# A change to a kernel

A Trainium2 kernel in raw Bass. Each change is traced through the code before it is run; then its result is given, and at the end why.

## The inputs

From the reference program:

~~~python
D_MODEL = 1024
BATCH = 1
SEQ = 1024
DEPTH = 1
N_MIXERS = 3
CHUNK = 64
Q_BLOCK = 128
RMS_EPS = 1e-6
LN_EPS = 1e-5
CONV_WIDTH = D_MODEL
CONV_K = 31
FOX_HEAD_DIM = 64
FOX_HEADS = D_MODEL // FOX_HEAD_DIM
FOX_WIDTH = FOX_HEADS * FOX_HEAD_DIM
SSM_WIDTH = D_MODEL
SSM_GROUP = 16
SSM_GROUPS = SSM_WIDTH // SSM_GROUP
SSM_STATE = 64
DT_MIN = 1e-3
DT_MAX = 1e-1
N_CONV_LAYERS = len(range(0, DEPTH, N_MIXERS))
N_FOX_LAYERS = len(range(1, DEPTH, N_MIXERS))
N_SSM_LAYERS = len(range(2, DEPTH, N_MIXERS))
kernel_name = "interleaved_conv_fox_s5_trunk"
~~~

The reference program's inputs, by name, type and shape:

~~~text
x: float32 [1, 1024, 1024]
norm_g: float32 [1, 1024]
a_w_in: float32 [1, 1024, 3072]
a_conv_w: float32 [1, 31, 1024]
a_conv_b: float32 [1, 1024]
a_ln_g: float32 [1, 1024]
a_ln_b: float32 [1, 1024]
a_w_out: float32 [1, 1024, 1024]
b_w_in: float32 [0, 1024, 4112]
b_f_bias: float32 [0, 16]
b_q_norm: float32 [0, 64]
b_k_norm: float32 [0, 64]
b_w_out: float32 [0, 1024, 1024]
c_w_in: float32 [0, 1024, 2048]
c_log_dt: float32 [0, 64]
c_a_re: float32 [0, 64, 64]
c_a_im: float32 [0, 64, 64]
c_b_re: float32 [0, 64, 64, 16]
c_b_im: float32 [0, 64, 64, 16]
c_c_re: float32 [0, 64, 16, 64]
c_c_im: float32 [0, 64, 16, 64]
c_d: float32 [0, 1024]
c_w_glu: float32 [0, 1024, 1024]
c_b_glu: float32 [0, 1024]
c_w_out: float32 [0, 1024, 1024]
~~~

## The kernel

This version passes the check below. Parts that the changes do not touch are left out, as marked.

~~~python
from contextlib import ExitStack
import concourse.bass as bass
from concourse import mybir
F32 = mybir.dt.float32
F32R = mybir.dt.float32r
ALU = mybir.AluOpType
ACT = mybir.ActivationFunctionType
P = 128
HALF = 512
RMS_EPS = 1e-6
LN_EPS = 1e-5
STAGES = [("ab", 0), ("ab", 1), ("ab", 2), ("ab", 3), ("ab", 4), ("ab", 5), ("ab", 6), ("ab", 7),
# ... lines 13 to 15 left out
CHAINS = ("odd", "before", "sum")
ROUNDS = [(chain, k) for k in range(1, 16) for chain in CHAINS if (chain, k) != ("before", 15)]
SUM_LAG = 2
LAGGED = [(chain, k - SUM_LAG * (chain == "sum")) for k in range(1, 16 + SUM_LAG) for chain in CHAINS
          if 0 < k - SUM_LAG * (chain == "sum") < 15 + (chain != "before")]
LAGGED.insert(LAGGED.index(("odd", 15)) + 2, ("y_odd", 0))
# ... lines 22 to 25 left out
                   (13, 0): [(3, 0), (3, 1)],
                   (16, 0): [(5, 0), (5, 1)],
                   (18, 1): [(6, 0), (6, 1)],
                   (20, 0): [(4, 0), (4, 1)]}
# ... lines 30 to 37 stand in the diff
            14: (161, 161, 177), 15: (177, 184, 190), 16: (190, 190, 208), 17: (208, 208, 225),
            18: (225, 225, 243), 19: (243, 243, 262), 20: (262, 262, 268), 21: (268, 268, 268),
            22: (268, 268, 268), 23: (268, 268, 268)}
FIRSTS_BY = {2: (0, 3), 3: (0, 3), 4: (3, 3), 5: (3, 3),
# ... lines 42 to 62 left out
CK = 4
# ... lines 64 to 70 left out
W_OP = {op: n + 1 for n, op in enumerate(W_OPS)}
W_IN_A = (1, 2, 4, 6)
W_PAUSES = {("lo", 2, 0): 2 * CK, ("21-", 3, 0): 4 * CK, ("12-11", 5, 0): 5 * CK, ("lo", 6, 0): 7 * CK}
CONTINUES = {3: 2, 4: 0, 6: 5}
ADDS = (("11",), ("11",), ("22",), ("21",), ("21", "12", "22"), ("22",), ("12",))
POSTS = [(b, part, q) for b in range(7) for q in range(4 + (b == 6))
         for part in (("22", "12") if (b, q) == (5, 3) else ADDS[b])]
POST = {post: n + 1 for n, post in enumerate(POSTS)}
EARLIER_ADD = {(b, part, q): max([i for i in range(b) if (i, part, min(q, 3)) in POST], default=None)
               for b, part, q in POSTS}
FIRST_PIECES = ((0, 0), (1, 0), (0, 1), (1, 1))
# ... lines 82 to 85 left out
def gated_conv_layer(nc, x, x_t, w_in, w_out, per_channel, identity, out):
    T, D = x.shape
    NT, KC = T // P, D // P
    HT = (per_channel.shape[1] // KC - 4) // 2
    PAD = HT - 1
    NH = T // HALF
    TPH = HALF // P
    UNITS = [m for kind, j in STAGES for m in ([("b", j), ("a", j)] if kind == "ab" else [("g", j)])]
    NU = len(UNITS)
# ... lines 95 to 98 left out
    STEP = {step: n + 1 for n, step in enumerate(STEPS)}
    STEP_END = {j: STEP[j, "y_even", 0] for j in VECTOR_TILES}
    FIRSTS = [(j, chain) for j in VECTOR_TILES for chain in CHAINS if (j, chain) != (SHARED_TILE, "before")]
    FIRST = {first: n + 1 for n, first in enumerate(FIRSTS)}
    SUMS = [(j, *step) for j in POOL_TILES for step in [*ROUNDS, ("less", 0), ("y_odd", 0), ("y_even", 0)]]
    SUMS += [(SHARED_TILE, "before", k) for k in range(1, HT - 1)]
    SUM = {step: n + 1 for n, step in enumerate(SUMS)}
# ... lines 106 to 109 left out
    PRODUCT = {product: n + 1 for n, product in enumerate(PRODUCTS)}
    PRODUCT_END = {j: PRODUCT[j, "sum", HT - 1] for j in POOL_TILES}
# ... lines 112 to 114 left out
    with ctx:
        def sb(name, shape, dt=F32, into=ctx):
            return into.enter_context(nc.sbuf_tensor(name, shape, dt))
        def sem(name):
            return ctx.enter_context(nc.semaphore(name))
        nat = sb("nat", [P, NT, D])
        x_hi = sb("x_hi", [P, KC, T], F32R)
        x_lo = sb("x_lo", [P, KC, T], F32R)
        sgate = sb("sgate", [P, KC, T])
        raw = sb("raw", [P, 2, KC * P])
        chan = sb("chan", [P, KC * (2 * HT + 4)])
        ident = sb("ident", [P, P])
        ones = sb("ones", [P, P])
        mean_sq = sb("mean_sq", [P, NT])
        rms = sb("rms", [P, NT])
        half_neg = sb("half_neg", [P, NT])
        stats = sb("stats", [P, NT, KC // 2, 6])
# ... lines 132 to 138 stand in the diff
        w_odd = chan[:, KC * HT:2 * KC * HT].rearrange("p (j k) -> p j k", k=HT)
        conv_b, ln_g, ln_b, norm_g = (
            chan[:, KC * (2 * HT + i):KC * (2 * HT + i + 1)] for i in range(4))
        sig = sb("sig", [P, 2, HALF])
        first = ExitStack()
        with first:
            w_hi = sb("w_hi", [P, 3, KC, P], F32R, first)
            w_lo = sb("w_lo", [P, 3, KC, P], F32R, first)
            u = sb("u", [P, 4, 3, PAD + HALF], F32, first)
            prod = sb("prod", [P, 4, HALF], F32, first)
            rows = sb("rows", [P, NT, 2 * P], F32, first)
            odd_sum = sb("odd_sum", [P, HALF], F32, first)
            pool_before = sb("pool_before", [P, 1 + HALF], F32, first)
            pconv = sb("pconv", [P, 2, HALF], F32, first)
        wb = {}
        for slot in (3, 0, 1, 2):
            if slot == 0:
                sb("wb_gap", [P, 2 * KC * P])
            wb[slot] = [sb(f"wb_{part}{slot}", [P, CK, HALF], F32R) for part in ("hi", "lo")]
        raw_late = sb("raw_late", [P, KC * P])
        acc = ctx.enter_context(nc.psum_tensor("acc", [P, 4, HALF], F32))
        mm = ctx.enter_context(nc.psum_tensor("mm", [P, 4, HALF], F32))
# ... lines 161 to 163 left out
        xt_in = [[sem(f"xt_in{h}{k}") for k in range(KC)] for h in range(NH)]
        x_in = [sem(f"x_in{t}") for t in range(NT)]
        raw_in = [sem(f"raw_in{i}") for i in range(2)]
        x_sq_in = [sem(f"x_sq_in{t}") for t in range(NT)]
        sumsq_ready = sem("sumsq_ready")
        ones_ready = sem("ones_ready")
        diag_ready = [sem(f"diag_ready{h}") for h in range(NH)]
# ... lines 171 to 198 left out
        ct_ready = sem("ct_ready")
        ct_copied = sem("ct_copied")
        stats_ready = sem("stats_ready")
# ... lines 202 to 211 stand in the diff
        v_ready = sem("v_ready")
        vhi_ready = sem("vhi_ready")
        vlo_ready = sem("vlo_ready")
# ... lines 215 to 219 left out
        post_done = sem("post_done")
        y_out = sem("y_out")
        def half_order(m):
            return HALF_ORDER.get(m, (0, 1))
        PASSES = [(0, 1), (1, 1), (0, 0), (1, 0), (2, 0), (3, 0), (2, 1), (3, 1)]
        PASSES += [(m, h) for m in range(4, NU) for h in half_order(m)]
        JOBS = []
        for m, h in PASSES:
            JOBS += [("unit", m, h)]
            JOBS += MID_TRANSPOSES.get((m, h), [])
            JOBS += [("conv", *jh) for jh in CONV_TRANSPOSES.get((m, h), [])]
        TURN = {job: n % 4 for n, job in enumerate(JOBS)}
        LATE = [("unit", m, h) for m, h in PASSES if m >= NU - 2]
        for n, job in enumerate(LATE):
            TURN[job] = TURN[LATE[n % 2]]
        GATED = [("gated", k, h) for h in range(NH) for k in range(KC)]
        FREE = [bank for bank in range(4) if bank not in (TURN[LATE[0]], TURN[LATE[1]])]
        for n, job in enumerate(GATED):
            TURN[job] = FREE[n % 2]
        BANK, EARLIER, LAST = TURN, {}, {}
        for job in JOBS + GATED:
            EARLIER[job] = LAST.get(BANK[job])
            LAST[BANK[job]] = job
# ... lines 243 to 252 stand in the diff
        def by_parity(columns):
            return columns.rearrange("p (s q) -> p s q", s=2)
        def y_part(j, parity):
# ... lines 256 to 262 stand in the diff
                return raw[:, "ba".index(which), :]
            return raw_late[:] if which == "b" else sig[:].rearrange("p s n -> p (s n)")
        def w_source(b, i):
            return w_raw("a" if b in W_IN_A else "b", i)
        def w_pair(b, i):
            return [part[:, 2 * i:2 * i + 2, :].rearrange("p k n -> p (k n)") for part in wb[b % 4]]
# ... lines 269 to 271 left out
        def v_pair(b, k):
            k0, h = V_SLOT[b]
            return x_hi[:, k0 + k, half(h)], x_lo[:, k0 + k, half(h)]
        def product_bank(b, q):
            if b == 6 and q >= TPH - 1:
                return acc[:, q % TPH, 0:HALF // 2]
            return acc[:, q, :] if b in (0, 4) else mm[:, ALT[q], :]
        def continued(b, q):
            return CONTINUES.get(b) if (b, q) not in ((6, TPH - 1), (6, TPH)) else None
        def piece_columns(b, q):
            if b == 6 and q >= TPH - 1:
                return slice(HALF // 2 * (q - TPH + 1), HALF // 2 * (q - TPH + 2))
            return slice(0, HALF)
        def product_count(b, q):
            return TPH * b + q + 1
        def vsum_count(b, k):
            return CK * V_SUM[b] + k + 1
        def out_part(part, t, cols=slice(0, HALF)):
            row, n = TPH * (part[0] == "2") + t, int(part[1]) - 1
            return nat[:, row, n * HALF + cols.start:n * HALF + cols.stop]
        def bank(job):
            return mm[:, BANK[job], :]
        def release(job):
            what, n, h = job
            if what == "unit":
                kind, j = UNITS[n]
                if kind == "b" and (j, h) in RAW_ORDER:
                    return sig_scaled, 3 * RAW_ORDER.index((j, h)) + 1
                if kind == "b":
                    return sig_ready, arrival(j, h) - len(RAW_ORDER)
                if kind == "a":
                    return u_ready, arrival(j, h)
                return g_read, NH * j + h + 1
            if what == "conv":
                return ct_copied, CT[n, h]
            return v_ready, KC * h + n + 1
        def wait_bank(pe, job):
            if EARLIER[job]:
                pe.wait_ge(*release(EARLIER[job]))
        def arrival(j, h):
            return NH * j + 1 + half_order(UNITS.index(("a", j))).index(h)
        def col_order(h, k):
            return KC * (1 - h) + k
        def rms_count(t):
            return ROW_ORDER.index(t) + 1 if t >= TPH else TPH + 1
# ... lines 317 to 349 left out
        def _(sp):
# ... lines 351 to 357 left out
            def load_first_weights(i):
                m, part = FIRST_PIECES[i]
# ... lines 360 to 366 left out
            sp.dma_start(ident[:], identity).then_inc(ident_in, 16)
# ... lines 368 to 385 left out
            def load_w_out(which, i, n, kp):
                sp.dma_start(w_raw(which, i).rearrange("p (k n) -> p k n", k=2),
                             w_out[n, 2 * kp + i]).then_inc(wo_in["ab".index(which)][i], 16)
# ... lines 389 to 392 left out
            def store(part, t, cols=slice(0, HALF)):
                row, n = TPH * (part[0] == "2") + t, int(part[1]) - 1
                sp.dma_start(out[row * P:(row + 1) * P, n * HALF + cols.start:n * HALF + cols.stop],
                             out_part(part, t, cols)).then_inc(y_out, 16)
            sp.wait_ge(wlo_ready, NU - 4)
            load_w_out("b", 0, 0, 0)
            sp.wait_ge(wlo_ready, NU - 3)
# ... lines 400 to 424 left out
            for q in range(TPH):
                sp.wait_ge(post_done, POST[1, "11", q])
# ... lines 427 to 430 left out
            for q in range(TPH):
                sp.wait_ge(post_done, POST[4, "21", q])
                store("21", q)
            for q in range(TPH):
                sp.wait_ge(post_done, POST[5, "22", q])
                store("22", q)
            for q in range(TPH + 1):
                sp.wait_ge(post_done, POST[6, "12", q])
                store("12", min(q, TPH - 1), piece_columns(6, q))
            sp.wait_ge(y_out, 16 * (NH * NT + 1))
        @block.tensor
        def _(pe):
            def spread_rms(h):
                for i in range(TPH):
                    pe.wait_ge(diag_ready[h], i + 1)
                    ins = nc.tensor.matmul(rms_spread(h)[:, i * P:(i + 1) * P], ones[:], diag(h, i), start=True, stop=True)
                ins.then_inc(rms_all_ready, 1)
            def unit_terms(m, h, k):
                for i, (w, xx) in enumerate(terms(w_hi, w_lo, x_hi, x_lo)):
                    ins = nc.tensor.matmul(bank(("unit", m, h)), w[:, m % 3, k, :], xx[:, k, half(h)],
                                           start=(k == 0 and i == 0), stop=(k == KC - 1 and i == 2))
                if k == KC - 1:
                    ins.then_inc(unit_ready[UNITS[m][0]], 1)
            def raw_term(m, h, k, i):
                piece = FIRST_PIECES.index((m, k // (KC // 2))) + 1
# ... lines 456 to 459 left out
                elif i == 1:
                    pe.wait_ge(xlo_raw, col_order(h, k) + 1)
                elif h == 1:
# ... lines 463 to 466 left out
            def project_raw(h):
# ... lines 468 to 470 left out
                for k in range(2 if h == 1 else 0, KC):
                    for m in range(2):
                        for i in range(3):
                            ins = raw_term(m, h, k, i)
                        if k == KC - 1:
                            ins.then_inc(unit_ready[UNITS[m][0]], 1)
                    if (h, k) == SPREAD_AT[1]:
                        spread_rms(1)
            def transpose_middle(m, h):
                for _, j, of in MID_TRANSPOSES.get((m, h), ()):
                    transpose_conv(j, of)
            def project(m, h):
# ... lines 483 to 487 left out
                for k in range(KC):
                    if k == KC // 2:
                        transpose_middle(m, h)
                    if (m, h) in ((2, 1), (4, 0)):
# ... lines 492 to 499 stand in the diff
                if j in STEP_END:
                    pe.wait_ge(steps_done, STEP_END[j])
                else:
                    pe.wait_ge(sums_done, SUM_END[j])
                for i in range(TPH):
                    start = Q * h + P * (i % 2)
# ... lines 506 to 520 stand in the diff
                for i, (v, w) in enumerate(terms(x_hi, x_lo, *wb[b % 4])):
                    ins = nc.tensor.matmul(product_bank(b, q), v[:, k0 + k, rows], w[:, k, piece_columns(b, q)],
                                           start=(k == 0 and i == 0 and continued(b, q) is None),
                                           stop=(k == CK - 1 and i == 2),
                                           skip_group_check=continued(b, q) is not None)
                if k == CK - 1:
                    ins.then_inc(product_ready, 1)
            def wait_operands(b, k):
                pe.wait_ge(vlo_ready, CK * b + k + 1)
                pe.wait_ge(wb_done, W_OP["lo", b, k // 2])
# ... lines 531 to 539 stand in the diff
                        earlier = 4 if q == TPH or (b, q) == (6, TPH - 1) else {2: 1, 3: 2, 4: 0, 5: 3, 6: 5}[b]
                        pe.wait_ge(post_done, POST[earlier, ADDS[earlier][-1], q % TPH])
                    for k in range(CK):
                        if q == 0:
                            wait_operands(b, k)
                        product_terms(b, q, k)
            pe.wait_ge(ones_ready, 1)
            for _ in range(WARM_UPS):
# ... lines 548 to 550 left out
            for m, h in PASSES[4:]:
                project(m, h)
                for jh in CONV_TRANSPOSES.get((m, h), []):
# ... lines 554 to 557 left out
        def _(act):
# ... lines 559 to 563 left out
            def split_raw(h, k):
                act.wait_ge(xt_in[h][k], 16)
                nc.scalar.activation(x_hi[:, k, half(h)], nat[:, k, half(h)], ACT.Copy,
                                     scale=norm_g[:, k:k + 1]).then_inc(xhi_raw, 1)
            def split_first(i):
                m, part = FIRST_PIECES[i]
                act.wait_ge(w_first_in[i], 16)
                nc.scalar.activation(w_hi[:, m, first_ks(part), :].rearrange("p k n -> p (k n)"),
                                     raw[:, m, first_columns(part)], ACT.Copy).then_inc(w_first_hi, 1)
            def rms_diagonal(t):
                act.wait_ge(ident_in, 16)
                act.wait_ge(rms_ready, rms_count(t))
                nc.scalar.activation(diag(t // TPH, t % TPH), ident[:], ACT.Copy,
                                     scale=rms[:, t:t + 1]).then_inc(diag_ready[t // TPH], 1)
            def copy_rms(h):
                act.wait_ge(rms_all_ready, NH - h)
                nc.scalar.activation(pconv[:, h, :], rms_spread(h), ACT.Copy).then_inc(rms_copied, 1)
# ... lines 581 to 584 left out
            def split_x(h, k):
                act.wait_ge(hn_ready, col_order(h, k) + 1)
                act.wait_ge(unit_ready["a"], arrival(1 - h, h))
                nc.scalar.activation(x_hi[:, k, half(h)], nat[:, k, half(h)], ACT.Copy).then_inc(xhi_ready, 1)
            def split_w(m):
# ... lines 590 to 592 left out
                nc.scalar.activation(w_hi[:, m % 3, :, :].rearrange("p k n -> p (k n)"), raw[:, m % 2, :],
                                     ACT.Copy).then_inc(whi_ready, 1)
            def count_used(m):
                kind, _ = UNITS[m]
                act.wait_ge(unit_ready[kind], NH * nth(kind, m))
            def read_unit(m, h):
                kind, j = UNITS[m]
                act.wait_ge(unit_ready[kind], arrival(j, h) if kind == "b" else NH * (nth(kind, m) - 1) + h + 1)
# ... lines 601 to 607 left out
            def first_tap(n):
                j, chain = FIRSTS[n]
                act.wait_ge(u_ready, NH * (j + 1))
# ... lines 611 to 613 left out
                if 2 <= use < 4:
                    act.wait_ge(hn_ready, NH * KC)
                elif use >= 4:
                    i, c = divmod(use - 4, len(CHAINS))
                    act.wait_ge(steps_done, last_step_on(VECTOR_TILES[i], CHAINS[c]))
                nc.scalar.activation(chain_bank(j, chain), chain_in(j, chain, 0), ACT.Identity,
                                     scale=tap(j, chain, 0), bias=bias(j, chain)).then_inc(firsts_ready, 1)
            def product(n):
                j, chain, k = PRODUCTS[n]
                if k == 0:
                    act.wait_ge(u_ready, NH * (j + 1))
                    if chain == "sum":
                        act.wait_ge(both_ready, j + 1)
                    if j == POOL_TILES[-1]:
                        act.wait_ge(sums_done, SUM_END[POOL_TILES[POOL_TILES.index(j) - 1]])
                    dst = pool_sum(chain)
                if k > 0 or j == SHARED_TILE:
                    slot = SLOTTED.index((j, chain, k))
# ... lines 632 to 634 left out
                nc.scalar.activation(dst, chain_in(j, chain, k), ACT.Identity, scale=tap(j, chain, k),
                                     bias=bias(j, chain) if k == 0 else 0.0).then_inc(prod_ready, 1)
            def copy_conv(j, h):
                act.wait_ge(ct_ready, CT[j, h])
                pair, side = divmod(CONV_ORDER.index(j), 2)
                if pair:
                    act.wait_ge(stats_ready, NT * pair)
                nc.scalar.activation(rows[:, TPH * h:TPH * (h + 1), side * P:(side + 1) * P],
                                     bank(("conv", j, h)).rearrange("p (t c) -> p t c", c=P),
                                     ACT.Copy).then_inc(ct_copied, 1)
            def split_w_out(b, i):
                if b == 0:
                    act.wait_ge(wo_in[1][i], 16)
                elif b in (1, 6):
                    act.wait_ge(wo_in[0][i], 16 if b == 1 else 64)
                else:
                    act.wait_ge(wb_done, W_OP[{2: "22-12", 3: "21-", 4: "+11", 5: "12-11"}[b], b, i])
                if b == 3:
                    count_used(NU - 1)
# ... lines 654 to 664 stand in the diff
            def split_v(b, k):
                if b in V_SUM:
                    act.wait_ge(vsum_ready, vsum_count(b, k))
                else:
                    k0, h = V_SOURCE[b]
                    act.wait_ge(v_ready, KC * h + k0 + k + 1)
                if b in (2, 3):
                    count_used(NU - 1)
                if b > 3:
                    act.wait_ge(product_ready, product_count(b - 4, TPH - 1))
                nc.scalar.activation(v_pair(b, k)[0], v_raw(b, k), ACT.Copy).then_inc(vhi_ready, 1)
# ... lines 676 to 679 left out
            for k in range(KC):
                if k > 0:
                    for i in PIECES_BEFORE.get(k, ()):
# ... lines 683 to 724 left out
            for m in range(2, NU):
                if 2 < m < NU - 2:
                    split_w(m + 2)
                for i, h in enumerate(half_order(m)):
                    while made < PRODUCTS_BY[m][i] or begun < FIRSTS_BY[m][i]:
                        if begun < FIRSTS_BY[m][i] and (made == PRODUCTS_BY[m][i] or FIRST_AFTER[begun] <= made):
                            first_tap(begun)
                            begun += 1
# ... lines 733 to 744 stand in the diff
                        split_w_out(0, 1)
                        for i in range(2):
# ... lines 747 to 766 stand in the diff
                split_w_out(2, i)
            for k in range(CK):
                split_v(2, k)
            for k in range(CK):
                split_v(3, k)
            for i in range(2):
                split_w_out(3, i)
            for i in range(2):
                split_w_out(4, i)
            for k in range(CK):
                split_v(4, k)
            for b in (5, 6):
                for k in range(CK):
                    split_v(b, k)
# ... lines 781 to 783 left out
        def _(dve):
# ... lines 785 to 789 left out
            def rms_diagonal(t):
                dve.wait_ge(ident_in, 16)
                dve.wait_ge(rms_ready, rms_count(t))
                nc.vector.tensor_scalar(diag(t // TPH, t % TPH), ident[:], rms[:, t:t + 1], None,
                                        ALU.mult).then_inc(diag_ready[t // TPH], 1)
            def make_hn(h, k):
                if k == 0:
                    dve.wait_ge(rms_copied, NH - h)
                dve.wait_ge(xt_in[h][k], 16)
                nc.vector.scalar_tensor_tensor(nat[:, k, half(h)], nat[:, k, half(h)], norm_g[:, k:k + 1],
                                               rms_spread(h), ALU.mult, ALU.mult).then_inc(hn_ready, 1)
            def split_raw(h, k):
                dve.wait_ge(xhi_raw, col_order(h, k) + 1)
                nc.vector.scalar_tensor_tensor(x_lo[:, k, half(h)], nat[:, k, half(h)], norm_g[:, k:k + 1],
                                               x_hi[:, k, half(h)].bitcast(F32), ALU.mult,
                                               ALU.subtract).then_inc(xlo_raw, 1)
            def split_first(i):
                m, part = FIRST_PIECES[i]
                dve.wait_ge(w_first_hi, i + 1)
                nc.vector.tensor_tensor(w_lo[:, m, first_ks(part), :].rearrange("p k n -> p (k n)"),
                                        raw[:, m, first_columns(part)],
                                        w_hi[:, m, first_ks(part), :].rearrange("p k n -> p (k n)").bitcast(F32),
                                        ALU.subtract).then_inc(w_first_lo, 1)
            def finish_w_lo():
                dve.wait_ge(whi_ready, 2)
                nc.vector.tensor_tensor(w_lo[:, 0, :, :].rearrange("p k n -> p (k n)"), raw[:, 1, :],
                                        w_hi[:, 0, :, :].rearrange("p k n -> p (k n)").bitcast(F32),
                                        ALU.subtract).then_inc(w3lo_ready, 1)
            def scale_gate(j, h):
                dve.wait_ge(unit_ready["b"], arrival(j, h))
                dve.wait_ge(rms_copied, NH - h)
                if j:
                    dve.wait_ge(u_ready, arrival(j - 1, h))
                nc.vector.tensor_tensor(sig[:, h, :], bank(("unit", 2 * j, h)), pconv[:, h, :],
                                        ALU.mult).then_inc(sig_scaled, 1)
            def conv_in_raw(j, h):
                dve.wait_ge(sig_scaled, 3 * RAW_ORDER.index((j, h)) + 2)
                nc.vector.tensor_tensor(sig[:, h, :], rms_spread(h), sig[:, h, :], ALU.mult).then_inc(sig_scaled, 1)
                conv_in(2 * j + 1, h)
            def conv_in(m, h):
                _, j = UNITS[m]
                dve.wait_ge(unit_ready["a"], arrival(j, h))
                if (j, h) in RAW_ORDER:
                    dve.wait_ge(sig_scaled, 3 * RAW_ORDER.index((j, h)) + 3)
                else:
                    dve.wait_ge(sig_ready, arrival(j, h) - len(RAW_ORDER))
                if j >= 4:
                    if j - 4 in STEP_END:
                        dve.wait_ge(steps_done, STEP[j - 4, "sum", HT - 1])
                    else:
                        dve.wait_ge(prod_ready, PRODUCT_END[j - 4])
                nc.vector.tensor_tensor(u[:, j % 4, 0:2, PAD + h * Q:PAD + (h + 1) * Q],
                                        bank(("unit", m, h)).rearrange("p (s q) -> p s q", q=Q),
                                        sig[:, h, :].rearrange("p (s q) -> p s q", q=Q), ALU.mult).then_inc(u_ready, 1)
            def step(n):
                j, chain, k = STEPS[n]
                if chain == "less":
                    dve.wait_ge(steps_done, STEP[j, "sum", HT - 1])
                    ins = nc.vector.tensor_tensor(y_part(j, 0), chain_bank(j, "sum"), odd_sum[:], ALU.subtract)
                elif chain == "y_odd":
                    dve.wait_ge(steps_done, STEP[j, "odd", HT - 1])
                    before = chain_bank(j, "before")
                    if j == VECTOR_TILES[0]:
                        dve.wait_ge(xlo_pool, NH * KC)
# ... lines 854 to 856 left out
                    ins = nc.vector.tensor_tensor(y_part(j, 1), before, odd_sum[:], ALU.add)
                elif chain == "y_even":
                    dve.wait_ge(steps_done, STEP[j, "less", 0])
                    before = pool_sum("before") if j == SHARED_TILE else chain_bank(j, "before")
                    ins = nc.vector.tensor_tensor(y_part(j, 0)[:, 1:HALF], y_part(j, 0)[:, 1:HALF],
                                                  before[:, 0:HALF - 1], ALU.subtract)
                else:
# ... lines 864 to 870 left out
                    ins = nc.vector.scalar_tensor_tensor(dst, chain_in(j, chain, k), tap(j, chain, k),
                                                         chain_bank(j, chain), ALU.mult, ALU.add)
                ins.then_inc(steps_done, 1)
            def take_stats(g, tiles=range(NT)):
                dve.wait_ge(ct_copied, max(CT[j, tiles[-1] // TPH] for j in CONV_ORDER[2 * g:2 * g + 2]))
                for t in tiles:
                    nc.vector.bn_stats(stats[:, t, g, :], rows[:, t, :]).then_inc(stats_ready, 1)
            def moments(h):
                dve.wait_ge(stats_ready, NT * (KC // 2 - 1) + TPH * (h + 1))
# ... lines 880 to 899 stand in the diff
                dve.wait_ge(g_read, NH * k + h + 1)
                nc.vector.tensor_tensor(sgate[:, k, half(h)], bank(("gated", k, h)), sgate[:, k, half(h)],
                                        ALU.mult).then_inc(v_ready, 1)
            def split_v(b, k):
                dve.wait_ge(vhi_ready, CK * b + k + 1)
                hi, lo = v_pair(b, k)
                nc.vector.tensor_tensor(lo, v_raw(b, k), hi.bitcast(F32), ALU.subtract).then_inc(vlo_ready, 1)
            def sum_v(b, k):
                if b == 2:
                    dve.wait_ge(v_ready, KC + k + 1)
                    dve.wait_ge(vlo_ready, k + 1)
                    operands = v_raw(0, k), v_raw(5, k), ALU.subtract
                elif b == 5:
                    dve.wait_ge(v_ready, KC + CK + k + 1)
                    dve.wait_ge(vsum_ready, vsum_count(2, k))
                    operands = v_raw(5, k), v_raw(3, k), ALU.add
                elif b == 4:
                    dve.wait_ge(vlo_ready, 3 * CK + k + 1)
                    dve.wait_ge(vsum_ready, vsum_count(5, k))
                    operands = v_raw(3, k), v_raw(2, k), ALU.subtract
                else:
                    dve.wait_ge(vsum_ready, vsum_count(4, k))
                    dve.wait_ge(vlo_ready, CK + k + 1)
                    operands = v_raw(1, k), v_raw(4, k), ALU.subtract
                nc.vector.tensor_tensor(v_raw(b, k), *operands).then_inc(vsum_ready, 1)
            def post(b, part, q):
                dve.wait_ge(product_ready, product_count(b, q))
                tile = min(q, TPH - 1)
                earlier = EARLIER_ADD[b, part, q]
                if earlier is None:
                    dve.wait_ge(x_in[TPH * (part[0] == "2") + tile], 16)
                else:
                    dve.wait_ge(post_done, POST[earlier, part, tile])
                total = out_part(part, tile, piece_columns(b, q))
                nc.vector.tensor_tensor(total, product_bank(b, q), total, ALU.add).then_inc(post_done, 1)
            def posts(b, columns=range(TPH + 1)):
                for post_b, part, q in POSTS:
                    if post_b == b and q in columns:
                        post(b, part, q)
# ... lines 939 to 945 left out
            nc.vector.tensor_tensor(w_sum[:], w_even, w_odd, ALU.add).then_inc(taps_ready, 1)
            nc.vector.tensor_tensor(bias_twice[:], conv_b, conv_b, ALU.add).then_inc(taps_ready, 1)
# ... lines 948 to 972 left out
            for m in range(2, NU):
# ... lines 974 to 986 left out
                for g in STATS_AT.get(m, []):
                    take_stats(g)
            assert done == len(STEPS)
# ... lines 990 to 1022 stand in the diff
            for k in range(CK):
                split_v(4, k)
            posts(2, (3,))
            for k in range(CK):
                split_v(5, k)
                sum_v(6, k)
            for k in range(CK):
                split_v(6, k)
            for b in range(3, 7):
                posts(b)
        @block.gpsimd
        def _(pool):
            def inverse_deviation(h):
                part = slice(TPH * h, TPH * (h + 1))
                pool.wait_ge(mv_ready, TPH * (h + 1))
                nc.gpsimd.tensor_scalar(var_eps[:, part], mean_var[:, part, 1], 1.0, LN_EPS, ALU.mult,
                                        ALU.add).then_inc(veps_ready, 1)
                pool.wait_ge(veps_ready, h + 1)
                nc.gpsimd.tensor_tensor(rstd[:, part], var_eps[:, part], half_neg[:, part],
                                        ALU.pow).then_inc(rstd_ready, 1)
            def inverse_rms(tiles):
                part = slice(tiles[0], tiles[-1] + 1)
                done = rms_count(tiles[0])
                pool.wait_ge(sumsq_ready, ROW_ORDER.index(tiles[-1]) + 1)
                nc.gpsimd.tensor_scalar(mean_sq[:, part], mean_sq[:, part], 1.0 / D, RMS_EPS, ALU.mult,
                                        ALU.add).then_inc(ms_ready, 1)
                pool.wait_ge(ms_ready, done)
                nc.gpsimd.tensor_tensor(rms[:, part], mean_sq[:, part], half_neg[:, part],
                                        ALU.pow).then_inc(rms_ready, 1)
            def finish_x_lo(h, k):
                pool.wait_ge(xhi_ready, col_order(h, k) + 1)
                nc.gpsimd.tensor_tensor(x_lo[:, k, half(h)], nat[:, k, half(h)], x_hi[:, k, half(h)].bitcast(F32),
                                        ALU.subtract).then_inc(xlo_pool, 1)
            def finish_w_lo(m):
                pool.wait_ge(whi_ready, m - 1)
# ... lines 1058 to 1067 stand in the diff
                    pool.wait_ge(wb_hi, 2 * b + i + 1)
                    hi, lo = w_pair(b, i)
                    ins = nc.gpsimd.tensor_tensor(lo, source, hi.bitcast(F32), ALU.subtract)
                elif what == "22-12":
                    pool.wait_ge(wo_in[0][i], 32)
                    pool.wait_ge(wo_in[1][i], 32)
                    ins = nc.gpsimd.tensor_tensor(source, source, w_raw("b", i), ALU.subtract)
                elif what == "+11":
                    pool.wait_ge(wo_in[1][i], 48)
                    pool.wait_ge(wb_done, W_OP["lo", 2, i])
                    ins = nc.gpsimd.tensor_tensor(source, source, w_raw("b", i), ALU.add)
                elif what == "21-":
                    pool.wait_ge(wo_in[1][i], 64)
                    pool.wait_ge(wb_done, W_OP["+11", 4, i])
                    ins = nc.gpsimd.tensor_tensor(source, source, w_raw("a", i), ALU.subtract)
                else:
                    pool.wait_ge(wo_in[1][i], 80)
                    pool.wait_ge(wo_in[0][i], 48)
                    ins = nc.gpsimd.tensor_tensor(source, source, w_raw("a", i), ALU.subtract)
                ins.then_inc(wb_done, 1)
            def add_lanes(j):
                pool.wait_ge(u_ready, NH * (j + 1))
                nc.gpsimd.tensor_tensor(u[:, j % 4, 2, PAD:], u[:, j % 4, 0, PAD:], u[:, j % 4, 1, PAD:],
                                        ALU.add).then_inc(both_ready, 1)
            def add_up(n):
                j, chain, k = SUMS[n]
                if chain == "less":
                    pool.wait_ge(sums_done, SUM[j, "sum", HT - 1])
                    ins = nc.gpsimd.tensor_tensor(pconv[:, 0, :], pconv[:, 0, :], pconv[:, 1, :], ALU.subtract)
                elif chain == "y_odd":
                    pool.wait_ge(sums_done, SUM[j, "less", 0])
                    ins = nc.gpsimd.tensor_tensor(y_part(j, 1), pconv[:, 1, :], pool_before[:, 1:1 + HALF], ALU.add)
                elif chain == "y_even":
                    ins = nc.gpsimd.tensor_tensor(y_part(j, 0), pconv[:, 0, :], pool_before[:, 0:HALF], ALU.subtract)
                else:
# ... lines 1103 to 1106 left out
                    if (j, k) == (SHARED_TILE, 1):
                        pool.wait_ge(sums_done, SUM_END[POOL_TILES[-1]])
                        summand = prod[:, SLOTTED.index((j, chain, 0)) % 4, :]
                    ins = nc.gpsimd.tensor_tensor(pool_sum(chain), summand,
                                                  prod[:, SLOTTED.index((j, chain, k)) % 4, :], ALU.add)
                ins.then_inc(sums_done, 1)
            pool.wait_ge(exponent_ready, 1)
            for t in range(TPH, NT):
# ... lines 1115 to 1126 left out
            for n in range(len(SUMS) + 1):
                while due < NU and n >= W_LO_AT[due] or summed < KC and (n, due) >= BOTH_AT[summed]:
# ... lines 1129 to 1136 left out
                add_up(n)
            assert (due, summed) == (NU, KC)
            w_out_op(*W_OPS[0])
            for h in range(NH):
# ... lines 1141 to 1148 stand in the diff
                    pool.wait_ge(vlo_ready, W_PAUSES[op])
                w_out_op(*op)
def kernel(**inputs):
    import numpy as np
# ... lines 1153 to 1157 left out
    T, D = x.shape
    KC = D // P
# ... lines 1160 to 1183 left out
~~~

## The check

Each version is built for the chip and then run in the instruction-level simulator with its race detector on. The run must end, and the outputs must be finite and agree with the reference within bounds. A version can fail by a data race, a semaphore race, a deadlock, NaN or inf, wrong values, a read of memory that it has not written, or a refusal by the build. The simulator fills memory that was never written with NaN and refuses most reads of bytes that still belong to an earlier tile.

## Change 1, to the kernel above

~~~diff
--- before.py
+++ after.py
@@ -30,8 +30,9 @@
 MID_TRANSPOSES = {(6, 1): [("conv", 0, 0), ("conv", 0, 1)],
                   (21, 1): [("conv", 7, 0), ("conv", 7, 1)]}
 STATS_AT = {10: [0], 14: [1], 19: [2]}
-NORM_SPREAD_AT = {(22, 1, 1): 0, (22, 1, 5): 1}
-POOL_SHIFTS = {0: (0, 2, 4, 6), 1: (0, 2, 4, 6)}
+MEAN_SPREAD_AT = {(22, 0, 4): 0, (22, 0, 7): 1}
+RSTD_SPREAD_AT = {(22, 1, 0): 0, (22, 1, 4): 1}
+POOL_SCALES = {0: (0, 2, 4, 6), 1: (0, 2, 4, 6)}
 STEPS_BY = {2: (0, 0, 0), 3: (0, 0, 12), 4: (12, 12, 29), 5: (29, 35, 41),
             6: (41, 41, 59), 7: (59, 65, 71), 8: (71, 71, 87), 9: (87, 94, 100),
             10: (100, 100, 118), 11: (118, 124, 130), 12: (130, 130, 148), 13: (148, 154, 161),
@@ -132,7 +133,6 @@
         mean_var = sb("mean_var", [P, NT, 2])
         var_eps = sb("var_eps", [P, NT])
         rstd = sb("rstd", [P, NT])
-        shift = sb("shift", [P, NT])
         w_sum = sb("w_sum", [P, KC, HT])
         bias_twice = sb("bias_twice", [P, KC])
         w_even = chan[:, 0:KC * HT].rearrange("p (j k) -> p j k", k=HT)
@@ -202,10 +202,10 @@
         mv_ready = sem("mv_ready")
         veps_ready = sem("veps_ready")
         rstd_ready = sem("rstd_ready")
-        shift_ready = sem("shift_ready")
-        spread_ready = sem("spread_ready")
-        shift_copied = sem("shift_copied")
-        y_scaled = sem("y_scaled")
+        mean_spread = sem("mean_spread")
+        rstd_spread = sem("rstd_spread")
+        rstd_copied = sem("rstd_copied")
+        y_centred = sem("y_centred")
         z_dve = sem("z_dve")
         z_pool = sem("z_pool")
         actv_ready = sem("actv_ready")
@@ -243,10 +243,10 @@
         CONV_JOBS = [(j, h) for kind, j, h in JOBS if kind == "conv"]
         CT = {jh: n + 1 for n, jh in enumerate(CONV_JOBS)}
         CONV_ORDER = [j for j, h in CONV_JOBS if h == 0]
-        DVE_SHIFTS = [(k, h) for h in range(NH) for k in range(KC) if k not in POOL_SHIFTS[h]]
-        Z_COUNT = {(k, h): sum(len(POOL_SHIFTS[i]) for i in range(h)) + POOL_SHIFTS[h].index(k) + 1
-                   for h in range(NH) for k in POOL_SHIFTS[h]}
-        Z_COUNT.update({kh: n + 1 for n, kh in enumerate(DVE_SHIFTS)})
+        DVE_SCALES = [(k, h) for h in range(NH) for k in range(KC) if k not in POOL_SCALES[h]]
+        Z_COUNT = {(k, h): sum(len(POOL_SCALES[i]) for i in range(h)) + POOL_SCALES[h].index(k) + 1
+                   for h in range(NH) for k in POOL_SCALES[h]}
+        Z_COUNT.update({kh: n + 1 for n, kh in enumerate(DVE_SCALES)})
         ALT = [BANK[LATE[2]], BANK[LATE[3]], *FREE]
         def y_half(k, h):
             return nat[:, k, :].rearrange("p (s n) -> p s n", s=2)[:, :, Q * h:Q * (h + 1)]
@@ -256,7 +256,7 @@
             return nat[:, j, parity * HALF:(parity + 1) * HALF]
         def norm_spread(h, what):
             return acc[:, 2 * h + what, :]
-        def shift_row(h):
+        def rstd_row(h):
             return rows[:, 2 * h:2 * h + 2, :].rearrange("p t c -> p (t c)")
         def w_raw(which, i):
             if i == 0:
@@ -492,8 +492,10 @@
                         wait_lo(pe, h, k)
                     if (m, h, k) == SPREAD_AT[0]:
                         spread_rms(0)
-                    if (m, h, k) in NORM_SPREAD_AT:
-                        spread_norm(NORM_SPREAD_AT[m, h, k])
+                    if (m, h, k) in MEAN_SPREAD_AT:
+                        spread_mean(MEAN_SPREAD_AT[m, h, k])
+                    if (m, h, k) in RSTD_SPREAD_AT:
+                        spread_rstd(RSTD_SPREAD_AT[m, h, k])
                     unit_terms(m, h, k)
             def transpose_conv(j, h):
                 wait_bank(pe, ("conv", j, h))
@@ -506,15 +508,20 @@
                     ins = nc.tensor.transpose(bank(("conv", j, h))[:, i * P:(i + 1) * P],
                                               y_part(j, i // 2)[:, start:start + P], ident[:])
                 ins.then_inc(ct_ready, 1)
-            def spread_norm(h):
+            def spread_mean(h):
+                pe.wait_ge(mv_ready, TPH * (h + 1))
+                for i in range(TPH):
+                    ins = nc.tensor.matmul(norm_spread(h, 0)[:, i * P:(i + 1) * P],
+                                           mean_var[:, TPH * h + i, 0:1].to_broadcast([P, P]), ident[:],
+                                           start=True, stop=True)
+                ins.then_inc(mean_spread, 1)
+            def spread_rstd(h):
                 pe.wait_ge(rstd_ready, h + 1)
-                for what, row, ready in ((0, rstd, rstd_ready), (1, shift, shift_ready)):
-                    pe.wait_ge(ready, h + 1)
-                    for i in range(TPH):
-                        t = TPH * h + i
-                        ins = nc.tensor.matmul(norm_spread(h, what)[:, i * P:(i + 1) * P],
-                                               row[:, t:t + 1].to_broadcast([P, P]), ident[:], start=True, stop=True)
-                    ins.then_inc(spread_ready, 1)
+                for i in range(TPH):
+                    t = TPH * h + i
+                    ins = nc.tensor.matmul(norm_spread(h, 1)[:, i * P:(i + 1) * P],
+                                           rstd[:, t:t + 1].to_broadcast([P, P]), ident[:], start=True, stop=True)
+                ins.then_inc(rstd_spread, 1)
             def product_terms(b, q, k):
                 k0, h = V_SLOT[b]
                 rows = slice(h * HALF + min(q, TPH - 1) * P, h * HALF + (min(q, TPH - 1) + 1) * P)
@@ -531,9 +538,9 @@
             def out_product(b):
                 for q in range(TPH + (b == 6)):
                     if b == 0:
-                        pe.wait_ge(y_scaled, KC * (q // 2 + 1))
-                        pe.wait_ge(z_dve, Z_COUNT[max(kh for kh in DVE_SHIFTS if kh[1] == q // 2)])
-                        pe.wait_ge(shift_copied, q // 2 + 1)
+                        pe.wait_ge(y_centred, KC * (q // 2 + 1))
+                        pe.wait_ge(z_dve, Z_COUNT[max(kh for kh in DVE_SCALES if kh[1] == q // 2)])
+                        pe.wait_ge(rstd_copied, q // 2 + 1)
                     elif b == 1:
                         pe.wait_ge(*release(LAST[ALT[q]]))
                     else:
@@ -654,11 +661,11 @@
                 if b > 3:
                     act.wait_ge(product_ready, product_count(b - 4, TPH - 1))
                 nc.scalar.activation(w_pair(b, i)[0], w_source(b, i), ACT.Copy).then_inc(wb_hi, 1)
-            def copy_shift(h):
-                act.wait_ge(spread_ready, NH * (h + 1))
-                nc.scalar.activation(shift_row(h), norm_spread(h, 1), ACT.Copy).then_inc(shift_copied, 1)
+            def copy_rstd(h):
+                act.wait_ge(rstd_spread, h + 1)
+                nc.scalar.activation(rstd_row(h), norm_spread(h, 1), ACT.Copy).then_inc(rstd_copied, 1)
             def act_norm(k, h):
-                act.wait_ge(z_pool if k in POOL_SHIFTS[h] else z_dve, Z_COUNT[k, h])
+                act.wait_ge(z_pool if k in POOL_SCALES[h] else z_dve, Z_COUNT[k, h])
                 wait_bank(act, ("gated", k, h))
                 nc.scalar.activation(by_parity(bank(("gated", k, h))), y_half(k, h), ACT.Silu, scale=ln_g[:, k:k + 1],
                                      bias=ln_b[:, k:k + 1]).then_inc(actv_ready, 1)
@@ -733,12 +740,27 @@
                         else:
                             product(made)
                             made += 1
-                    for _, j, of in MID_TRANSPOSES.get((m, h), ()):
-                        copy_conv(j, of)
-                    if m == NU - 3 and h == 1:
+                    if (m, h) == (NU - 3, 1):
                         act.wait_ge(steps_done, len(STEPS))
                         act.wait_ge(sums_done, len(SUMS))
                         split_w_out(0, 0)
+                    for _, j, of in MID_TRANSPOSES.get((m, h), ()):
+                        copy_conv(j, of)
+                    if (m, h) == (NU - 2, 1):
+                        copy_rstd(0)
+                        act_norm(0, 0)
+                        copy_rstd(1)
+                        act_norm(1, 0)
+                    if (m, h) == (NU - 1, 0):
+                        for k in range(2, 6):
+                            act_norm(k, 0)
+                    if (m, h) == (NU - 1, 1):
+                        split_v(0, 0)
+                        split_v(0, 1)
+                        act_norm(6, 0)
+                        split_v(0, 2)
+                        split_v(0, 3)
+                        act_norm(7, 0)
                     if UNITS[m][0] != "a" and m > 2:
                         read_unit(m, h)
                     if m == NU - 3 and h == 1:
@@ -747,20 +769,10 @@
                             split_w_out(1, i)
                     for jh in CONV_TRANSPOSES.get((m, h), []):
                         copy_conv(*jh)
-                    if m == NU - 2 and h == 0:
-                        copy_shift(0)
-                        copy_shift(1)
-                    if m == NU - 2 and h == 1:
-                        for k in range(CK):
-                            act_norm(k, 0)
-                    if m == NU - 1 and h == 0:
-                        for k in range(CK):
-                            act_norm(CK + k, 0)
-                            split_v(0, k)
             assert made == len(PRODUCTS) and begun == len(FIRSTS)
             for k in range(CK):
+                act_norm(k, 1)
                 split_v(1, k)
-                act_norm(k, 1)
             for k in range(CK, KC):
                 act_norm(k, 1)
             for i in range(2):
@@ -880,20 +892,17 @@
                 for t in range(TPH * h, TPH * (h + 1)):
                     nc.vector.bn_aggr(mean_var[:, t, :],
                                       stats[:, t, :, :].rearrange("p g s -> p (g s)")).then_inc(mv_ready, 1)
-            def negate_mean(h):
-                dve.wait_ge(rstd_ready, h + 1)
-                part = slice(TPH * h, TPH * (h + 1))
-                nc.vector.scalar_tensor_tensor(shift[:, part], mean_var[:, part, 0], -1.0, rstd[:, part], ALU.mult,
-                                               ALU.mult).then_inc(shift_ready, 1)
-            def normalise(k, h):
-                dve.wait_ge(spread_ready, NH * h + 1)
-                nc.vector.tensor_tensor(y_half(k, h), by_parity(norm_spread(h, 0)), y_half(k, h),
-                                        ALU.mult).then_inc(y_scaled, 1)
-                if k not in POOL_SHIFTS[h]:
-                    dve.wait_ge(shift_copied, h + 1)
-                    dve.wait_ge(y_scaled, KC * h + k + 1)
-                    nc.vector.tensor_tensor(y_half(k, h), by_parity(norm_spread(h, 1)), y_half(k, h),
-                                            ALU.add).then_inc(z_dve, 1)
+            def centre(k, h):
+                dve.wait_ge(mean_spread, h + 1)
+                nc.vector.tensor_tensor(y_half(k, h), y_half(k, h), by_parity(norm_spread(h, 0)),
+                                        ALU.subtract).then_inc(y_centred, 1)
+            def scale(k, h):
+                if k in POOL_SCALES[h]:
+                    return
+                dve.wait_ge(rstd_copied, h + 1)
+                dve.wait_ge(y_centred, KC * h + k + 1)
+                nc.vector.tensor_tensor(y_half(k, h), y_half(k, h), by_parity(norm_spread(h, 1)),
+                                        ALU.mult).then_inc(z_dve, 1)
             def gate(k, h):
                 n = KC * h + k
                 dve.wait_ge(actv_ready, n + 1)
@@ -990,33 +999,36 @@
             for h in range(NH):
                 take_stats(KC // 2 - 1, range(TPH * h, TPH * (h + 1)))
                 moments(h)
-            for h in range(NH):
-                negate_mean(h)
-            for k in range(KC):
-                normalise(k, 0)
-                if k >= CK:
-                    gate(k - CK, 0)
-            for k in range(CK):
-                normalise(k, 1)
+            for k in range(CK):
+                centre(k, 0)
+                scale(k, 0)
+            for k in range(CK, KC):
+                centre(k, 0)
+                scale(k, 0)
+                gate(k - CK, 0)
+            for k in range(CK):
+                centre(k, 1)
+                scale(k, 1)
                 gate(CK + k, 0)
-            for k in range(CK):
                 split_v(0, k)
-            for k in range(CK, KC):
-                normalise(k, 1)
-                gate(k - CK, 1)
-            for k in range(CK):
+            for k in range(CK):
+                centre(CK + k, 1)
+                scale(CK + k, 1)
+                gate(k, 1)
                 split_v(1, k)
             for k in range(CK):
                 sum_v(2, k)
+            for k in range(CK):
+                split_v(2, k)
+            posts(0)
+            posts(1, (0,))
             for k in range(CK, KC):
                 gate(k, 1)
-            for k in range(CK):
-                split_v(2, k)
+            posts(1, (1,))
             for k in range(CK):
                 sum_v(5, k)
                 split_v(3, k)
-            posts(0)
-            posts(1)
+            posts(1, (2, 3))
             posts(2, (0, 1, 2))
             for k in range(CK):
                 sum_v(4, k)
@@ -1058,10 +1070,10 @@
                 nc.gpsimd.tensor_tensor(w_lo[:, m % 3, :, :].rearrange("p k n -> p (k n)"), raw[:, m % 2, :],
                                         w_hi[:, m % 3, :, :].rearrange("p k n -> p (k n)").bitcast(F32),
                                         ALU.subtract).then_inc(wlo_ready, 1)
-            def add_shift(k, h):
-                pool.wait_ge(shift_copied, h + 1)
-                pool.wait_ge(y_scaled, KC * h + k + 1)
-                nc.gpsimd.tensor_tensor(y_half(k, h), y_half(k, h), by_parity(shift_row(h)), ALU.add).then_inc(z_pool, 1)
+            def scale(k, h):
+                pool.wait_ge(rstd_copied, h + 1)
+                pool.wait_ge(y_centred, KC * h + k + 1)
+                nc.gpsimd.tensor_tensor(y_half(k, h), y_half(k, h), by_parity(rstd_row(h)), ALU.mult).then_inc(z_pool, 1)
             def w_out_op(what, b, i):
                 source = w_source(b, i)
                 if what == "lo":
@@ -1141,8 +1153,8 @@
                 inverse_deviation(h)
             w_out_op(*W_OPS[1])
             for h in range(NH):
-                for k in POOL_SHIFTS[h]:
-                    add_shift(k, h)
+                for k in POOL_SCALES[h]:
+                    scale(k, h)
                 w_out_op(*W_OPS[2 + h])
             for op in W_OPS[4:]:
                 if op in W_PAUSES:
~~~

### Trace

1. Hunks, in order.
- Constants: `NORM_SPREAD_AT` becomes `MEAN_SPREAD_AT` at (22,0,4),(22,0,7) and `RSTD_SPREAD_AT` at (22,1,0),(22,1,4); `POOL_SHIFTS` is renamed.
- `shift` leaves SBUF.
- Semaphores become `mean_spread`, `rstd_spread`, `rstd_copied`, `y_centred`.
- `DVE_SCALES`, `Z_COUNT`, `rstd_row` are renamings.
- TensorE: two spreads write `acc` banks 0,2 and 1,3; product 0's waits are renamed.
- ScalarE: `copy_rstd`; `split_w_out(0, 0)` moves ahead of `copy_conv`; `act_norm` and `split_v` calls are redistributed.
- VectorE: `centre` and `scale` replace `normalise`; gates, splits and posts are reordered.
- GpSimd: `scale` multiplies by `rstd_row`.

2. Arithmetic. Before: y*rstd + (-mean*rstd). After: (y - mean)*rstd. `spread_mean` multiplies a broadcast column of `mean_var` by `ident`, so column c of every output row holds token c's mean, the form used for `rstd` before. `mean_var[:, t, 0:1]` is a one-element column, written by `bn_aggr`, which increments `mv_ready`; `pe.wait_ge(mv_ready, TPH * (h + 1))` waits for 4 or 8. Values and first writes close here.

3. Could the earlier mean spread overwrite chain data in `acc`? `mv_ready` rises only from `moments`, placed on VectorE after `assert done == len(STEPS)`. ScalarE also waits `steps_done, len(STEPS)` before the last `copy_conv`, whose rows feed the statistics. Chain use is over, and this closes.

4. PSUM banks. `mean` for h is in acc[2h], `rstd` in acc[2h+1]. ScalarE reads acc[2h+1] in `copy_rstd`; VectorE's `scale` waits `rstd_copied, h + 1` before reading it. The Trainium skill says two engines on one bank and quadrant collide, reads included; the wait separates them. GpSimd reads SBUF `rstd_row`, since it has no PSUM access. Product 0 at q=0 overwrites acc[0] after `y_centred` 8, `z_dve` 4, `rstd_copied` 1; q=2 after 16, 8, 2. All readers are covered.

5. Does moving `split_w_out(0, 0)` before `copy_conv` at (21,1) block? Its waits are `steps_done`, `sums_done`, and `wo_in[1][0]`. The conv transpose on TensorE itself needs finished sums, and statistics group 3 is taken only after all steps. None of the printed producers needs this `copy_conv`, so no cycle appears there.

6. ScalarE at (22,1): `copy_rstd(0)` needs `rstd_spread` 1, issued at k=0 of that pass on TensorE. `act_norm(0, 0)` needs `z_pool` 1, which needs `rstd_copied` 1 and `y_centred` 1. `copy_rstd(1)` needs TensorE at k=4. `act_norm(1, 0)` needs `z_dve` 1 from `scale(1, 0)`. These proceed.

7. ScalarE at (23,0): `act_norm(2..5, 0)`. GATED alternates between two banks, so (2,0) waits `v_ready` 1, (3,0) 2, (4,0) 3, (5,0) 4. VectorE gates 0,1,2,3 run beside `centre(4..7, 0)`; gate(3,0) needs `actv_ready` 4, already issued before `act_norm(5, 0)`. Then at (23,1): `split_v(0,0)`, `(0,1)`, `act_norm(6,0)` waiting `v_ready` 5, `split_v(0,2)`, `(0,3)`, `act_norm(7,0)` waiting 6. VectorE does gate(4,0), split_v(0,0), gate(5,0), split_v(0,1), gate(6,0), split_v(0,2), gate(7,0), split_v(0,3). Each wait names an earlier issue of the other engine, so this middle stretch closes.

8. The tail, first trips. ScalarE: `act_norm(k, 1)` then `split_v(1, k)` for k=0..3. VectorE: `centre(CK + k, 1)`, `scale`, `gate(k, 1)`, `split_v(1, k)`. act_norm(0,1) waits `v_ready` 7, and act_norm(2,1) waits 9, from gate(0,1). After k=3, `v_ready` is 12 and `vhi_ready` is 8. `sum_v(2, k)` waits `v_ready` 9..12 and `vlo_ready` 1..4, all met.

9. The tail, last trips. VectorE now runs `split_v(2, k)` directly after `sum_v(2, k)`, then `posts(0)` and `posts(1, (0,))`, and only then `gate(4..7, 1)`. Previously those gates stood before `split_v(2, k)`. Question: can ScalarE reach its `split_v(2, 0)` before gate(4,1)?
ScalarE's order is `for k in range(CK, KC): act_norm(k, 1)`, then `split_w_out(2, i)`, then `split_v(2, k)`. Each `act_norm` calls `wait_bank(act, ("gated", k, h))`.
- gated(4,1), n=12, FREE[0]: earlier is gated(2,1), `v_ready` 11: met.
- gated(5,1), n=13, FREE[1]: earlier is gated(3,1), `v_ready` 12: met.
- gated(6,1), n=14, FREE[0]: earlier is gated(4,1); `release` gives `v_ready, KC * h + n + 1` = 8+4+1 = 13.
The 13th increment is VectorE's gate(4,1).

10. The other side. VectorE's `split_v(2, 0)` has `dve.wait_ge(vhi_ready, CK * b + k + 1)` = 9. Increments of `vhi_ready` come from ScalarE's `split_v`: four for b=0, four for b=1, eight in all; the ninth is `split_v(2, 0)`, queued behind `act_norm(6, 1)`. VectorE waits for 9 while gate(4,1) stands behind that wait; ScalarE waits for 13 while the ninth split stands behind it. The skill's PSUM page calls both queues strict FIFO, so neither later instruction can pass. The printed gates supply exactly 16 `v_ready` increments, all on VectorE, in this order, so no other source fills the gap.

11. Would TensorE or GpSimd break the ring? Product 0 can finish and product 1 at q=0,1 waits only `g_read`; its q=2 waits `v_ready` 15. Neither engine increments `v_ready` or `vhi_ready` in the printed code. The circle stays shut. Earlier accesses in steps 3, 4 and 7 leave no printed race.

12. Weighing: the arithmetic, banks and first writes hold. The moved VectorE splits of b=2 ahead of gates 4..7 of half 1 form a two-engine cycle independent of timing. The forecast is a deadlock in the tail, with ScalarE at `v_ready` 13 and VectorE at `vhi_ready` 9.

Verdict before the run: it deadlocks (chance of passing: 3 in 100).

### Result

The version deadlocked.

~~~text
DeadlockException: Deadlock detected!
simulate(): machine quiescent with 47 timeline(s) still parked — deadlock:
  core 0 I-154: parked on SemWait { wait: SyncWait { sync_type: semaphore, id: 195, ant_name: Some("wb_done"), wait_mode: sem_ge_imm, wait_value: Some(9), wait_reg: None }, receive_overhead_ns: 0 }
  core 0 I-1812: parked on SemWait { wait: SyncWait { sync_type: semaphore, id: 187, ant_name: Some("v_ready"), wait_mode: sem_ge_imm, wait_value: Some(15), wait_reg: None }, receive_overhead_ns: 29 }
~~~

## Trying a fix

Steps 9 and 10 found this ring. The printed `v_ready` 15 is step 11's TensorE wait at product 1, q=2; `wb_done` 9 is likely a left-out SP wait. Both sit behind the ring, whose own waits, 13 and `vhi_ready` 9, lie outside the printed excerpt.

~~~diff
--- before.py
+++ after.py
@@ -1019,10 +1019,10 @@
             for k in range(CK):
                 sum_v(2, k)
+            for k in range(CK, KC):
+                gate(k, 1)
             for k in range(CK):
                 split_v(2, k)
             posts(0)
             posts(1, (0,))
-            for k in range(CK, KC):
-                gate(k, 1)
             posts(1, (1,))
             for k in range(CK):
~~~

With gates 4 to 7 first, `v_ready` reaches 13 and 14, ScalarE finishes `act_norm(7, 1)` and reaches the ninth `vhi_ready`. Semaphore totals and the order of `POSTS` stay. The remaining risk is `posts(0)` ahead of `split_v(3, k)`: its `x_in` loads are left out, and if SP queues them behind work needing `vlo_ready` 16, another ring appears. A pass is likelier, since the change's intended early posts suggest early loads. Chance of passing: 80 in 100.

The patched version passed the check.

The run confirms that gates before `split_v(2, k)` open the ring, and that `posts(0)` may stand ahead of `split_v(3, k)` in this order; it was not run on a chip. The patch cures the fault. It gives up posting product 0 and q=0 of product 1 ahead of gates 4 to 7. Moving ScalarE's `act_norm(6, 1)` and `act_norm(7, 1)` behind `split_v(2, k)` is another place; there `posts(0)` would still stand ahead of gates 4 to 7, and whether it could finish there rests on the left-out `x_in` loads. The SP wait and the `x_in` loads were guesses at left-out lines.

## Why change 1 failed

The deciding rule is in-order queues: the Trainium skill's PSUM page calls ScalarE and VectorE strict FIFO, so an increment queued behind a parked wait cannot arrive. Before the change, VectorE ran `gate(k, 1)` for k = 4..7 ahead of its `split_v(2, k)`, which protected the same ScalarE order.

A chip would hang too, because the waits and FIFO queues are the same there.

The trace in hindsight. Steps 9 and 10 decided it. One word in step 11 is too strong: product 1 at q = 0 does not wait only for `g_read`, because `wait_operands` also waits for `vlo_ready` and `wb_done`; the verdict does not rest on it. The result settles that neither TensorE nor GpSimd breaks the ring. Step 11's `g_read` release for q = 0 and 1 rests on the kind of the last units, in partly left-out `STAGES`; the verdict does not need it. The patched version keeps the new mean and rstd spreads, so step 2's arithmetic and step 4's bank ordering pass the check there. The trace named no second fault, and the runs showed none.

To carry over. When a change reorders one engine's queue, list for each moved wait the increment that meets it, and check what stands ahead of that increment on the engine that issues it, bank releases such as `wait_bank` included. Follow each wait found there in the same way, until it is met or the chain comes back to the moved wait.
